# A change to a kernel

A Trainium2 kernel in Tile for eight cores. Each change is traced through the code before it is run; then its result is given, and at the end why.

## The inputs

From the reference program:

~~~python
D_MODEL = 1024
BATCH = 1
SEQ = 1024
DEPTH = 1
N_META = 16
CHUNK = 128
PAD = CHUNK - N_META
RET_HEADS = 4
RET_QK_DIM = 128
RET_V_DIM = 256
SWA_Q_HEADS = 16
SWA_KV_HEADS = 4
SWA_GROUP = SWA_Q_HEADS // SWA_KV_HEADS
SWA_HEAD_DIM = 64
SWA_WINDOW = 128
D_FF = 4 * D_MODEL
EPS = 1e-6
RET_QK_W = RET_HEADS * RET_QK_DIM
RET_V_W = RET_HEADS * RET_V_DIM
SWA_Q_W = SWA_Q_HEADS * SWA_HEAD_DIM
SWA_KV_W = SWA_KV_HEADS * SWA_HEAD_DIM
IN_SPLITS = (RET_QK_W, RET_QK_W, RET_V_W, RET_V_W, SWA_Q_W, SWA_KV_W, SWA_KV_W, D_MODEL, D_MODEL)
D_IN = 2 * RET_QK_W + 2 * RET_V_W + SWA_Q_W + 2 * SWA_KV_W + 2 * D_MODEL
kernel_name = 'hybrid_retention_swa_block'
_drawn_inputs = setup_float32
def setup_float32(seed: int = 0) -> dict:
    key = jax.random.key(0)
    ks = jax.random.split(key, 16)
    f = jnp.float32
    nrm = lambda k, shape, scale: jax.random.normal(k, shape, f) * scale
    return {
        'x': nrm(ks[0], (BATCH, SEQ, D_MODEL), 1.0),
        'meta_tokens': nrm(ks[1], (N_META, D_MODEL), 1.0),
        'mix_norm_g': 1.0 + nrm(ks[2], (DEPTH, D_MODEL), 0.02),
        'w_in': nrm(ks[3], (DEPTH, D_MODEL, D_IN), D_MODEL ** -0.5),
        'ret_norm_g': 1.0 + nrm(ks[4], (DEPTH, RET_HEADS, RET_V_DIM), 0.02),
        'q_norm_g': 1.0 + nrm(ks[5], (DEPTH, SWA_HEAD_DIM), 0.02),
        'k_norm_g': 1.0 + nrm(ks[6], (DEPTH, SWA_HEAD_DIM), 0.02),
        'sinks': nrm(ks[7], (DEPTH, SWA_Q_HEADS), 0.5),
        'w_ret_branch': nrm(ks[8], (DEPTH, RET_V_W, D_MODEL), RET_V_W ** -0.5),
        'w_swa_branch': nrm(ks[9], (DEPTH, SWA_Q_W, D_MODEL), SWA_Q_W ** -0.5),
        'w_out': nrm(ks[10], (DEPTH, D_MODEL, D_MODEL), D_MODEL ** -0.5),
        'mlp_norm_g': 1.0 + nrm(ks[11], (DEPTH, D_MODEL), 0.02),
        'w_up': nrm(ks[12], (DEPTH, D_MODEL, D_FF), D_MODEL ** -0.5),
        'w_down': nrm(ks[13], (DEPTH, D_FF, D_MODEL), D_FF ** -0.5),
    }
def setup_float32(seed=0):
    import zlib
    import numpy as np
    out = dict(_drawn_inputs(seed))
    spreads = {}
    factors = {'mix_norm_g': 3.69,
     'ret_norm_g': 8.0,
     'q_norm_g': 8.0,
     'k_norm_g': 8.0,
     'sinks': 8.0,
     'mlp_norm_g': 3.228}
    for name, (base, spread) in spreads.items():
        noise = np.random.default_rng([zlib.crc32(name.encode()), seed]).standard_normal(out[name].shape)
        drawn = base * np.exp(spread * noise) if base else spread * noise
        out[name] = __import__('jax').numpy.asarray(drawn.astype(out[name].dtype))
    for name, factor in factors.items():
        out[name] = (out[name] * factor).astype(out[name].dtype)
    return out
def setup_inputs():
    return {k: jnp.asarray(v).astype(jnp.bfloat16) for k, v in setup_float32(0).items()}
~~~

## The kernel

This version passes the check below. Parts that the changes do not touch are left out, as marked.

~~~python
import numpy as np
import ml_dtypes
import concourse.bass as bass
from concourse import mybir
F32 = mybir.dt.float32
BF = mybir.dt.bfloat16
ACTF = mybir.ActivationFunctionType
ALU = mybir.AluOpType
AX = mybir.AxisListType
D = 1024
EPS = 1e-6
RING = 12
GROUPS = [list(range(8))]
T0 = 504
C_VDEC, C_ODEC, C_FLAG, C_NSLOPE, C_HALO, C_MB = 0, 5, 9, 10, 14, 16
NC_TAB = C_MB + 256
def input_shard_spec():
    return {}
def _tables():
    tab = np.zeros((8, 128, NC_TAB), np.float64)
    i = np.arange(128)
    for c in range(8):
        p, j = c // 2, c % 2
        lg = np.log1p(-(2.0 ** (-5.0 - p)))
        for b in range(4):
            t = j * 512 + b * 128 + i
            tab[c, :, C_VDEC + b] = np.exp(-lg * (t - T0)) * 128.0**-0.5
            tab[c, :, C_ODEC + b] = 256 * EPS * np.exp(-2 * lg * (t - T0))
        if j == 0:
            tab[c, :16, C_VDEC + 4] = np.exp(-lg * (i[:16] - 16 - T0)) * 128.0**-0.5
        tab[c, :, C_FLAG] = j
        slopes = 2.0 ** (-8.0 * np.arange(1, 17) / 16)
        tab[c, :, C_NSLOPE : C_NSLOPE + 4] = -slopes[p * 4 : p * 4 + 4][None]
        tab[c, :, C_HALO] = -1e30 if j == 0 else 0.0
        mb = tab[c, :, C_MB:].reshape(128, 4, 4, 16)
# ... lines 36 to 50 left out
    return tab.astype(np.float32), dm.astype(np.float32), cb.astype(bf)
def kernel(tc, ins, outs):
# ... lines 53 to 66 left out
    with (
        tc.sbuf_pool(name="const", bufs=1) as cp,
        tc.sbuf_pool(name="work", bufs=2) as wp,
        tc.psum_pool(name="mm", bufs=3) as pm,
        tc.psum_pool(name="qk", bufs=2) as pq,
        tc.psum_pool(name="tr", bufs=2) as pt,
        tc.psum_pool(name="st", bufs=1) as ps,
    ):
# ... lines 75 to 77 left out
        def ring(nm):
            return wp.tile([128, 8, 512], BF, name=nm, tag="ring", bufs=RING)
        cb = cp.tile([128, 258], BF, name="cb")
        nc.sync.dma_start(out=cb[:], in_=cb_d[:, :])
        ident = cb[:, 0:128]
# ... lines 83 to 85 left out
        xt = [cp.tile([16 if t == 5 else 128, D], BF, name=f"xt{t}", tag=f"x{t}") for t in range(7)]
        def ldx(t, row):
            nc.sync.dma_start(out=xt[t][:], in_=x[bass.ds(row, 128), :])
# ... lines 89 to 91 left out
        nc.scalar.dma_start(out=xt[5][:], in_=meta[:, :])
# ... lines 93 to 99 left out
        wq = ring("wq")
        nc.sync.dma_start(out=wq[:, :, 128:384], in_=w_in[:, :, bass.ds(sp4 * 256 + 3072, 256)])
        nc.sync.dma_start(out=wq[:, :, 0:128], in_=w_in[:, :, bass.ds(sp4 * 128, 128)])
        wrg = ring("wrg")
        nc.sync.dma_start(out=wrg[:, :, 0:256], in_=w_in[:, :, bass.ds(sp4 * 256 + 2048, 256)])
        wgt = ring("wgt")
        for n in range(2):
            nc.sync.dma_start(
                out=wgt[:, :, n * 256 : n * 256 + 256], in_=w_in[:, :, bass.ds(sp4 * 256 + 4608 + n * 1024, 256)]
            )
        gpid = nc.gpsimd.partition_id()
        gp4 = gpid // 2
        tab = cp.tile([128, NC_TAB], F32, name="tab")
        nc.gpsimd.dma_start(out=tab[:], in_=tab_d[bass.ds(gpid, 1), :, :].rearrange("o p c -> p (o c)"))
        negh = cp.tile([128, 4], F32, name="negh")
        nc.gpsimd.memset(negh[:], -0.5)
        dist = cp.tile([128, 256], F32, name="dist")
        nc.gpsimd.dma_start(out=dist[:], in_=dm_d[:, :])
        sink_b = cp.tile([128, 4], BF, name="sink_b")
        nc.gpsimd.dma_start(out=sink_b[:], in_=ins["sinks"][0:1, bass.ds(gp4 * 4, 4)].to_broadcast([128, 4]))
        vec2 = cp.tile([12, 128], BF, name="vec2")
        nc.gpsimd.dma_start(out=vec2[0:8, :], in_=ins["mlp_norm_g"][0].rearrange("(k p) -> k p", p=128))
        nc.gpsimd.dma_start(out=vec2[8:10, :], in_=ins["ret_norm_g"][0, bass.ds(gp4, 1), :].rearrange("o (k p) -> (o k) p", p=128))
        for r, nm in ((10, "q_norm_g"), (11, "k_norm_g")):
            nc.gpsimd.dma_start(
                out=vec2[r : r + 1, :].rearrange("a (h d) -> a h d", h=2),
                in_=ins[nm][0:1, :].unsqueeze(1).to_broadcast([1, 2, 64]),
            )
        nc.gpsimd.dma_start(out=xt[6][0:64, :], in_=x[bass.ds(gpid * 64, 64), :])
        nc.gpsimd.dma_start(out=xt[6][64:128, :], in_=x[bass.ds(gpid * 64 + 512, 64), :])
        bulk = []
        def wpiece(nm, src):
            w = ring(nm)
            d = nc.sync.dma_start(out=w[:], in_=src)
            if len(bulk) >= 2:
                tc.add_manual_dep(
                    d.ins,
                    bulk[-2].ins.name,
                    mybir.DependencyInfo(mybir.DependencyClass.Sync, mybir.DependencyReason.DATA),
                    reason="bulk loads stay two deep",
                )
            bulk.append(d)
            return w
        half = lambda w, n: w[:, :, n * 512 : n * 512 + 512]
        wb = [[wpiece(f"w{b}{n}", half(w, n)) for n in range(2)] for b, w in (("r", w_r), ("s", w_s))]
        wo = [wpiece(f"wo{n}", half(w_o, n)) for n in range(2)]
        wu = [wpiece(f"wu{n}", half(w_u, n)) for n in range(8)]
        wd = [wpiece(f"wd{n}", w_d[:, (n % 4) * 8 : (n % 4) * 8 + 8, (n // 4) * 512 : (n // 4) * 512 + 512]) for n in range(8)]
        kT = cp.tile([128, 2, 656], BF, name="kT")
        nc.vector.memset(kT[:], 0.0)
        vmeta = cp.tile([128, 4, 64], BF, name="vmeta")
        nc.vector.memset(vmeta[:], 0.0)
        onesf = cp.tile([128, 128], F32, name="onesf")
        nc.vector.memset(onesf[:], 1.0)
        onesb = cp.tile([128, 1], BF, name="onesb")
        nc.vector.memset(onesb[:], 1.0)
        gm = cp.tile([128, 8], F32, name="gm")
        gv = cp.tile([128, 12], F32, name="gv")
        g_mix, g_mlp, g_ret = gm[:], gv[:, 0:8], gv[:, 8:10]
        xg = cp.tile([128, 8, 656], BF, name="xg", tag="xgt")
        xoT = cp.tile([128, 8, 128], BF, name="xoT")
        F7 = lambda nm: cp.tile([128, 7], F32, name=nm)
        ss, mse, rs, rs2, vsc, e64, eo, rsh, rs8 = (
            F7(n) for n in ("ss", "mse", "rs", "rs2", "vsc", "e64", "eo", "rsh", "rs8")
        )
        rows = lambda t: slice(0, 16 if t == 5 else 128)
        toks = lambda t: slice(t * 128, t * 128 + (16 if t == 5 else 128))
        def vec_cols(dst, src, n):
            vec_ps = pt.tile([128, n], BF, name="tr", tag="tr")
            nc.tensor.transpose(vec_ps[:], src[:], ident[0:n, 0:n])
            nc.vector.tensor_copy(dst, vec_ps[:])
        def rms_pow(o, a, e, n):
            nc.gpsimd.tensor_scalar(o, a, e, None, ALU.add)
            nc.gpsimd.tensor_tensor(o, o, n, ALU.pow)
        def prep(t):
            p, n = rows(t), rows(t).stop
            tp = pt.tile([128, 8, 128], BF, name="tr", tag="tr")
            for k in range(8):
                nc.tensor.transpose(tp[:, k, 0:n], xt[t][:, k * 128 : k * 128 + 128], ident[p, p])
            if t == 6:
# ... lines 180 to 194 stand in the diff
                nc.vector.reciprocal(rs2[p, c], mse[p, c])
            nc.vector.tensor_scalar(e64[p, c], mse[p, c], 64 * EPS, None, ALU.mult)
            if t != 4:
                vt = 4 if t == 5 else t
                nc.vector.tensor_tensor(vsc[p, c], rs2[p, c], tab[p, C_VDEC + vt : C_VDEC + vt + 1], ALU.mult)
        ktok, vtil, vsw, kn = {}, {}, {}, {}
        ssk = F7("ssk")
        rkn = F7("rkn")
# ... lines 203 to 217 stand in the diff
                ktok[t] = cp.tile([p.stop, 128], BF, name=f"ktok{t}")
                nc.scalar.copy(ktok[t][:], kp[p, 0:128])
                vtil[t] = cp.tile([p.stop, 256], BF, name=f"vtil{t}")
                nc.vector.tensor_scalar(vtil[t][:], kp[p, 128:384], vsc[p, c], None, ALU.mult)
            rms_pow(rkn[p, c], ssk[p, c], e64[p, c], negh[p, 0:1])
        def kv2(t):
            p, c = rows(t), slice(t, t + 1)
            kp = kps[t]
            vsw[t] = cp.tile([p.stop, 64], BF, name=f"vsw{t}")
            nc.vector.tensor_scalar(vsw[t][:], kp[p, 448:512], rs[p, c], None, ALU.mult)
            kn[t] = cp.tile([p.stop, 2, 64], BF, name=f"kn{t}")
            nc.vector.tensor_scalar(
                kn[t][:], kp[p, 384:448].unsqueeze(1).to_broadcast([p.stop, 2, 64]), rkn[p, c], None, ALU.mult
            )
        def s_update(t, n):
            nc.tensor.matmul(s_ps[:], lhsT=ktok[t][:], rhs=vtil[t][:], start=n == 0, stop=True, skip_group_check=True)
            nc.scalar.copy(s_loc[n][:], s_ps[:])
        gqk = cp.tile([128, 1], F32, name="gqk")
        sink = cp.tile([128, 4], F32, name="sink")
        bias = cp.tile([128, 4, 3, 128], F32, name="bias", tag="bias")
        def scales():
            nc.vector.tensor_scalar(rsh[:, 0:4], rs[:, 0:4], 0.5, None, ALU.mult)
            nc.vector.tensor_scalar(rs8[:, 0:4], rs[:, 0:4], 8.0, None, ALU.mult)
            nc.vector.tensor_tensor(eo[:, 0:4], mse[:, 0:4], tab[:, C_ODEC : C_ODEC + 4], ALU.mult)
            nc.vector.scalar_tensor_tensor(gqk[:], gv[:, 10:11], 8.0, gv[:, 11:12], ALU.mult, ALU.mult)
            nc.vector.tensor_copy(sink[:], sink_b[:])
        def biases():
            for h in range(4):
                nc.vector.tensor_scalar(
                    bias[:, h, 1:3, :],
                    dist[:].rearrange("p (a c) -> p a c", a=2),
                    tab[:, C_NSLOPE + h : C_NSLOPE + h + 1],
                    None,
                    ALU.mult,
                )
            nc.vector.tensor_scalar(bias[:, :, 0, :], bias[:, :, 1, :], tab[:, C_HALO : C_HALO + 1], None, ALU.add)
        qn, sqT, qps, rqs = {}, {}, {}, {}
        def qs(b):
            qp = pq.tile([128, 256], F32, name="qk", tag="qk") if b < 2 else pm.tile([128, 256], F32, name="mm", tag="mm")
            qps[b] = qp
            for k in range(8):
                nc.tensor.matmul(
                    qp[:], lhsT=xg[:, k, toks(b)], rhs=wq[:, k, 128:384], start=k == 0, stop=k == 7
                )
            sqj = wp.tile([128, 256], F32, name="sqj", tag="sqj")
            nc.scalar.activation(sqj[:], qp[:], ACTF.Square)
            ssq = wp.tile([128, 4], F32, name="ssq", tag="ssq")
            nc.vector.reduce_sum(ssq[:], sqj[:].rearrange("p (h d) -> p h d", h=4), axis=AX.X)
            rq = wp.tile([128, 4], F32, name="rq", tag="rq")
            rms_pow(rq[:], ssq[:], e64[:, b : b + 1], negh[:])
            rqs[b] = rq
        def qnorm(b):
            qn[b] = wp.tile([128, 4, 64], BF, name="qn", tag="qn")
            nc.vector.tensor_tensor(
                qn[b][:],
                qps[b][:].rearrange("p (h d) -> p h d", h=4),
                rqs[b][:].unsqueeze(2).to_broadcast([128, 4, 64]),
                ALU.mult,
            )
        def qt(b):
            tp = pt.tile([128, 2, 128], BF, name="tr", tag="tr")
            for f in range(2):
                nc.tensor.transpose(tp[:, f, :], qn[b][:].rearrange("p h d -> p (h d)")[:, f * 128 : f * 128 + 128], ident)
            sqT[b] = cp.tile([128, 2, 128], BF, name=f"sqT{b}")
            nc.scalar.copy(sqT[b][:], tp[:])
        def ktr():
            ktp = pt.tile([128, 656], BF, name="tr", tag="tr")
            for n, t in enumerate((4, 0, 1, 2, 3, 5)):
                m = rows(t).stop
# ... lines 287 to 376 stand in the diff
        scT = cp.tile([128, 4, 128], BF, name="scT")
        sg, yr_ = {}, {}
        s_in = cp.tile([128, 256], BF, name="s_in")
# ... lines 380 to 390 stand in the diff
                nc.tensor.transpose(krp[:, b * 128 : b * 128 + 128], ktok[b][:], ident)
            nc.scalar.copy(rkT[:], krp[:])
        def rscore():
            scp = pm.tile([128, 4, 128], F32, name="mm", tag="mm")
            for b in range(4):
# ... lines 396 to 411 stand in the diff
            nc.tensor.matmul(op[:], lhsT=rqT[:, s], rhs=s_in[:], start=False, stop=True)
            junk = wp.tile([128, 256], BF, name="junko", tag="junko")
            c = slice(b, b + 1)
# ... lines 415 to 420 stand in the diff
            s = slice(b * 128, b * 128 + 128)
            yp = pt.tile([128, 2, 128], BF, name="tr", tag="tr")
            for f in range(2):
                nc.tensor.transpose(yp[:, f, :], yr_[b][:, f * 128 : f * 128 + 128], ident)
            for f in range(2):
                nc.scalar.mul(yr_send[:, f, s], yp[:, f, :], g_ret[:, f : f + 1])
        rsb = cp.tile([128, 512], F32, name="rsb", tag="x5")
        tg_send = [cp.tile([128, 2, 512], BF, name=f"tg_send{br}", tag=f"x{2 + br}") for br in range(2)]
        def rowscale():
            dg = cp.tile([128, 4, 128], F32, name="dg", tag="x4")
            nc.vector.tensor_tensor(
                dg[:],
                ident.unsqueeze(1).to_broadcast([128, 4, 128]),
                rsh[:, 0:4].unsqueeze(2).to_broadcast([128, 4, 128]),
                ALU.mult,
            )
            rb_ps = pm.tile([128, 4, 128], F32, name="mm", tag="mm")
# ... lines 438 to 451 stand in the diff
        sched.__enter__()
        s_all = cp.tile([128, 8, 256], BF, name="s_all")
        yr_recv = cp.tile([128, 2, 512], BF, name="yr_recv")
        yw_recv = cp.tile([128, 2, 512], BF, name="yw_recv")
        tg_recv = [cp.tile([128, 2, 512], BF, name=f"tg_recv{br}") for br in range(2)]
        with tc.collective(
            replica_groups=GROUPS,
            shared_outs=[s_all[:], yr_recv[:], yw_recv[:], tg_recv[0][:], tg_recv[1][:]],
            sems=5,
        ) as cc:
            def a2a(i, dst, src):
                inc = cc.remote_dma_broadcast_einops(
                    dst[:], src[:], remote_sem=cc.sems[i], rearrange="R p f (S t) -> S p f (R t)"
# ... lines 465 to 539 stand in the diff
                s_all[:, bass.ds((vpid // 2) * 2, 1), :].rearrange("p o f -> p (o f)"),
                tab[:, C_FLAG : C_FLAG + 1],
# ... lines 542 to 568 stand in the diff
            nc.gpsimd.tensor_tensor(xg2[:], xoT[:], g_mlp.unsqueeze(2).to_broadcast([128, 8, 128]), ALU.mult)
            hg2 = cp.tile([128, 8], F32, name="hg2")
            nc.vector.tensor_scalar(hg2[:], g_mlp, 0.5, None, ALU.mult)
            mg = cp.tile([128, 8, 128], BF, name="mg", tag="x4")
            mr = cp.tile([128, 8, 128], F32, name="mr", tag="s_all2")
            for br, recv in ((0, yr_recv), (1, yw_recv)):
                for g in range(4):
                    bp = pm.tile([128, 2, 128], F32, name="mm", tag="mm")
                    for m in range(2):
                        for kk in range(8):
                            pr_, f = kk // 2, kk % 2
                            c0 = (g % 2) * 256 + m * 128
                            nc.tensor.matmul(
                                bp[:, m, :],
                                lhsT=wb[br][g // 2][:, kk, c0 : c0 + 128],
                                rhs=recv[:, f, pr_ * 128 : pr_ * 128 + 128],
                                start=kk == 0,
                                stop=kk == 7,
                            )
                    s = slice(g * 2, g * 2 + 2)
                    tgv = tg_recv[br][:, :, g * 128 : g * 128 + 128]
                    if br == 0:
                        nc.vector.scalar_tensor_tensor(mr[:, s, :], tgv, 1.0, bp[:], ALU.add, ALU.mult)
                    else:
                        t2 = wp.tile([128, 2, 128], F32, name="t2", tag="t2")
                        nc.vector.scalar_tensor_tensor(t2[:], tgv, 1.0, bp[:], ALU.add, ALU.mult)
                        nc.vector.tensor_tensor(mg[:, s, :], t2[:], mr[:, s, :], ALU.add)
            h1T = cp.tile([128, 8, 128], BF, name="h1T", tag="x0")
            h1g = cp.tile([128, 8, 128], BF, name="h1g", tag="x1")
            for g in range(4):
                hp_ = pm.tile([128, 2, 128], F32, name="mm", tag="mm")
                for m in range(2):
                    c0 = (g % 2) * 256 + m * 128
                    for k in range(8):
                        nc.tensor.matmul(
                            hp_[:, m, :], lhsT=wo[g // 2][:, k, c0 : c0 + 128], rhs=mg[:, k, :], start=k == 0, stop=k == 7
                        )
                for m in range(2):
                    mm_ = g * 2 + m
                    nc.vector.scalar_tensor_tensor(
                        h1g[:, mm_, :], hp_[:, m, :], hg2[:, mm_ : mm_ + 1], xg2[:, mm_, :], ALU.mult, ALU.add
                    )
                nc.vector.scalar_tensor_tensor(
# ... lines 612 to 621 stand in the diff
                        lhsT=wu[q][:, k, m * 128 : m * 128 + 128],
                        rhs=h1g[:, k, :],
                        start=k == 0,
                        stop=k == 7,
                    )
# ... lines 627 to 645 stand in the diff
        with tc.collective(replica_groups=GROUPS, shared_outs=[fallA[:], fallB[:]], sems=3) as cc2:
            for i, (fall, c0, w) in enumerate(((fallA, 0, 512), (fallB, 512, 256), (fallB, 768, 256))):
                n, o = c0 // 512, c0 % 512
                dp = pm.tile([128, w], F32, name="mm", tag="mm")
                for k in range(32):
                    nc.tensor.matmul(
                        dp[:], lhsT=uT[:, k, :], rhs=wd[n * 4 + k // 8][:, k % 8, o : o + w], start=k == 0, stop=k == 31
                    )
                fin = cp.tile([128, w], BF, name=f"fin{i}")
                nc.vector.scalar_tensor_tensor(fin[:], dp[:], rm[:], h1[:, c0 : c0 + w], ALU.mult, ALU.add)
                inc = cc2.remote_dma_broadcast_einops(
                    fall[:, :, o : o + w], fin[:], remote_sem=cc2.sems[i], repeat="R p f -> S p R f"
                )
                cc2.wait_inc(cc2.sems[i], inc, acquire=[fall[:, :, o : o + w]])
                for jj in range(2):
                    (nc.sync if jj == 0 else nc.scalar).dma_start(
                        out=ov[jj, :, :, c0 : c0 + w], in_=fall[jj * 64 : jj * 64 + 64, :, o : o + w]
                    )
        sched.__exit__(None, None, None)
~~~

## The check

Each version is built for the chip and then run in the instruction-level simulator with its race detector on. The run must end, and the outputs must be finite and agree with the reference within bounds. A version can fail by a data race, a semaphore race, a deadlock, NaN or inf, wrong values, a read of memory that it has not written, or a refusal by the build. The simulator fills memory that was never written with NaN and refuses most reads of bytes that still belong to an earlier tile. Tile gives a tile its slot at its first write; tiles of one tag take their slots in the order in which the code first writes them, while other ready work may be reordered; a deadlock over slots is found when the kernel is built.

## Change 1, to the kernel above

~~~diff
--- before.py
+++ after.py
@@ -180,15 +180,15 @@
                 nc.scalar.copy(xoT[:], tp[:])
                 return
             nc.vector.tensor_tensor(
-                xg[:, 0:5, toks(t)], tp[:, 0:5, 0:n], g_mix[:, 0:5].unsqueeze(2).to_broadcast([128, 5, n]), ALU.mult
-            )
-            for k in range(5, 8):
-                nc.scalar.mul(xg[:, k, toks(t)], tp[:, k, 0:n], g_mix[:, k : k + 1])
-        def xsq(t):
+                xg[:, :, toks(t)], tp[:, :, 0:n], g_mix.unsqueeze(2).to_broadcast([128, 8, n]), ALU.mult
+            )
+        def xsqA(t):
+            p = rows(t)
+            junk = wp.tile([128, D], BF, name="junk", tag="z")
+            nc.scalar.activation(junk[p, :], xt[t][:], ACTF.Square, accum_out=ss[p, t : t + 1])
+        def xsqD(t):
             p = rows(t)
             c = slice(t, t + 1)
-            junk = wp.tile([128, D], BF, name="junk", tag="z")
-            nc.scalar.activation(junk[p, :], xt[t][:], ACTF.Square, accum_out=ss[p, c])
             nc.vector.tensor_scalar(mse[p, c], ss[p, c], 1.0 / D, EPS, ALU.mult, ALU.add)
             nc.gpsimd.tensor_tensor(rs[p, c], mse[p, c], negh[p, 0:1], ALU.pow)
             if t != 4:
@@ -203,15 +203,19 @@
         s_ps = ps.tile([128, 256], F32, name="s_ps", tag="st")
         s_loc = [cp.tile([128, 256], BF, name=f"s_loc{b}") for b in range(5)]
         kps = {}
-        def kv(t):
-            p, c = rows(t), slice(t, t + 1)
-            kp = pm.tile([128, 512], F32, name="mm", tag="mm")
-            kps[t] = kp
-            for lo, hi in ((384, 512),) if t == 4 else ((128, 384), (0, 128), (384, 512)):
+        def kvm(t, parts=((128, 384), (0, 128), (384, 512))):
+            p = rows(t)
+            if t not in kps:
+                kps[t] = pm.tile([128, 512], F32, name="mm", tag="mm")
+            kp = kps[t]
+            for lo, hi in parts:
                 for k in range(8):
                     nc.tensor.matmul(
                         kp[p, lo:hi], lhsT=xg[:, k, toks(t)], rhs=wkv[:, k, lo:hi], start=k == 0, stop=k == 7
                     )
+        def kve(t):
+            p, c = rows(t), slice(t, t + 1)
+            kp = kps[t]
             junk = wp.tile([128, 64], BF, name="junkk", tag="junkk")
             nc.scalar.activation(junk[p, :], kp[p, 384:448], ACTF.Square, accum_out=ssk[p, c])
             if t != 4:
@@ -287,90 +291,112 @@
                 nc.tensor.transpose(ktp[:, n * 128 : n * 128 + m], kn[t][:].rearrange("p a b -> p (a b)"), ident[0:m, 0:m])
             nc.vector.tensor_scalar(kT[0:64, 0, :], ktp[0:64, :], gqk[0:64, :], None, ALU.mult)
             nc.vector.tensor_scalar(kT[64:128, 1, :], ktp[64:128, :], gqk[64:128, :], None, ALU.mult)
-        sc_, pr_, den_, nm_, yw_ = {}, {}, {}, {}, {}
         yw_send = cp.tile([128, 2, 512], BF, name="yw_send", tag="x1")
+        smeta = cp.tile([128, 16, 16], F32, name="smeta")
+        negm0 = cp.tile([128, 16], F32, name="negm0")
+        W = [{} for _ in range(4)]
+        def metas():
+            smp = ps.tile([128, 16, 16], F32, name="smp", tag="st")
+            for b in range(4):
+                for h in range(4):
+                    nc.tensor.matmul(
+                        smp[:, b * 4 + h, :], lhsT=sqT[b][:, h // 2, :], rhs=kT[:, h % 2, 640:656], start=True, stop=True
+                    )
+            nc.vector.tensor_tensor(
+                smeta[:], smp[:], tab[:, C_MB : C_MB + 256].rearrange("p (a m) -> p a m", m=16), ALU.add
+            )
+            nc.vector.tensor_reduce(negm0[:], smeta[:], AX.X, ALU.max, negate=True)
         def QK(b):
-            smp = ps.tile([128, 4, 16], F32, name="smp", tag="st")
-            for h in range(4):
-                nc.tensor.matmul(
-                    smp[:, h, :], lhsT=sqT[b][:, h // 2, :], rhs=kT[:, h % 2, 640:656], start=True, stop=True
-                )
-            qks = []
+            w = W[b]
+            w["qk"] = []
             for hp in range(2):
                 qk = pq.tile([128, 2, 256], F32, name="qk", tag="qk")
-                qks.append(qk)
+                w["qk"].append(qk)
                 for hh in range(2):
                     nc.tensor.matmul(
                         qk[:, hh, :], lhsT=sqT[b][:, hp, :], rhs=kT[:, hh, b * 128 : b * 128 + 256], start=True, stop=True
                     )
-            sc = wp.tile([128, 4, 272], F32, name="sc", tag="sc")
-            m0 = wp.tile([128, 4], F32, name="m0", tag="m0")
-            mx = wp.tile([128, 4], F32, name="mx", tag="mx")
-            nm = wp.tile([128, 4], F32, name="nm", tag="nm")
-            es = wp.tile([128, 4], F32, name="es", tag="es")
-            nc.vector.tensor_tensor(
-                sc[:, :, 0:16],
-                smp[:],
-                tab[:, C_MB + b * 64 : C_MB + b * 64 + 64].rearrange("p (h m) -> p h m", h=4),
-                ALU.add,
-            )
-            nc.vector.reduce_max(m0[:], sc[:, :, 0:16], axis=AX.X)
-            nc.vector.tensor_tensor(m0[:], m0[:], sink[:], ALU.max)
-            for h in range(4):
+            w["sc"] = wp.tile([128, 4, 272], F32, name="sc", tag="sc")
+            for nm in ("mx", "nm", "es", "den"):
+                w[nm] = wp.tile([128, 4], F32, name=nm, tag=nm)
+            w["pr"] = wp.tile([128, 4, 272], BF, name="pr", tag="pr")
+        def meta_cols(b):
+            nc.gpsimd.tensor_copy(W[b]["sc"][:, :, 0:16], smeta[:, b * 4 : b * 4 + 4, :])
+        def scores(b, hp):
+            w = W[b]
+            for hh in range(2):
+                h = hp * 2 + hh
                 nc.vector.tensor_tensor_reduce(
-                    sc[:, h, 16:272].rearrange("p (a c) -> p a c", a=2),
-                    qks[h // 2][:, h % 2, :].rearrange("p (a c) -> p a c", a=2),
+                    w["sc"][:, h, 16:272].rearrange("p (a c) -> p a c", a=2),
+                    w["qk"][hp][:, hh, :].rearrange("p (a c) -> p a c", a=2),
                     bias[:, h, 0:3:2, :] if b == 0 else bias[:, h, 1:3, :],
                     1.0,
-                    m0[:, h : h + 1],
+                    sink[:, h : h + 1],
                     ALU.add,
                     ALU.max,
-                    mx[:, h : h + 1],
-                )
-            nc.vector.tensor_scalar(nm[:], mx[:], -1.0, None, ALU.mult)
-            nc.vector.tensor_tensor(es[:], sink[:], mx[:], ALU.subtract)
-            den = wp.tile([128, 4], F32, name="den", tag="den")
-            pr = wp.tile([128, 4, 272], BF, name="pr", tag="pr")
-            for h in range(4):
+                    w["mx"][:, h : h + 1],
+                )
+            if b > 0:
+                negmax(b, hp)
+        def negmax(b, hp):
+            w = W[b]
+            c = slice(hp * 2, hp * 2 + 2)
+            nc.vector.scalar_tensor_tensor(
+                w["nm"][:, c], w["mx"][:, c], -1.0, negm0[:, b * 4 + hp * 2 : b * 4 + hp * 2 + 2], ALU.mult, ALU.min
+            )
+        def exps(b, hp):
+            w = W[b]
+            for h in (hp * 2, hp * 2 + 1):
                 nc.scalar.activation(
-                    pr[:, h, :], sc[:, h, :], ACTF.Exp, bias=nm[:, h : h + 1], accum_out=den[:, h : h + 1]
-                )
-            nc.scalar.activation(es[:], es[:], ACTF.Exp)
-            prm = wp.tile([128, 4, 32], BF, name="prm", tag="prm")
-            nc.gpsimd.tensor_copy(prm[:], pr[:, :, 0:32])
-            nc.gpsimd.tensor_tensor(den[:], den[:], es[:], ALU.add)
-            pr_[b] = (pr, prm, den)
-        pT_ = {}
+                    w["pr"][:, h, :], w["sc"][:, h, :], ACTF.Exp, bias=w["nm"][:, h : h + 1], accum_out=w["den"][:, h : h + 1]
+                )
+            if hp == 1:
+                nc.gpsimd.tensor_tensor(w["es"][:], sink[:], w["nm"][:], ALU.add)
+                nc.scalar.activation(w["es"][:], w["es"][:], ACTF.Exp)
+                w["prm"] = wp.tile([128, 4, 32], BF, name="prm", tag="prm")
+                nc.gpsimd.tensor_copy(w["prm"][:], w["pr"][:, :, 0:32])
+                nc.gpsimd.tensor_tensor(w["den"][:], w["den"][:], w["es"][:], ALU.add)
         def PT(b):
-            pr, prm, den = pr_[b]
-            pp = pt.tile([128, 4, 2, 128], BF, name="tr", tag="tr")
+            w = W[b]
+            w["pp"] = pt.tile([128, 4, 2, 128], BF, name="tr", tag="tr")
             for h in range(4):
                 for kk in range(2):
-                    nc.tensor.transpose(pp[:, h, kk, :], pr[:, h, 16 + kk * 128 : 144 + kk * 128], ident)
-            pmt = pt.tile([128, 128], BF, name="tr", tag="tr")
-            nc.tensor.transpose(pmt[:], prm[:].rearrange("p h m -> p (h m)"), ident)
-            pT = wp.tile([128, 4, 2, 128], BF, name="pT", tag="pT")
-            pmT = wp.tile([128, 128], BF, name="pmT", tag="pmT")
-            nc.vector.tensor_copy(pT[:], pp[:])
-            nc.scalar.copy(pmT[:], pmt[:])
-            nc.vector.reciprocal(den[:], den[:])
-            pT_[b] = (pT, pmT)
+                    nc.tensor.transpose(w["pp"][:, h, kk, :], w["pr"][:, h, 16 + kk * 128 : 144 + kk * 128], ident)
+            w["pmt"] = pt.tile([128, 128], BF, name="tr", tag="tr")
+            nc.tensor.transpose(w["pmt"][:], w["prm"][:].rearrange("p h m -> p (h m)"), ident)
+        def PTe(b):
+            w = W[b]
+            w["pT"] = wp.tile([128, 4, 2, 128], BF, name="pT", tag="pT")
+            w["pmT"] = wp.tile([128, 128], BF, name="pmT", tag="pmT")
+            nc.vector.tensor_copy(w["pT"][:], w["pp"][:])
+            nc.scalar.copy(w["pmT"][:], w["pmt"][:])
         def PV(b):
-            pT, pmT = pT_[b]
-            den = pr_[b][2]
+            w = W[b]
             yo = pm.tile([128, 4, 64], F32, name="mm", tag="mm")
+            w["yo"] = yo
+            for h in range(4):
+                nc.tensor.matmul(
+                    yo[:, h, :], lhsT=w["pT"][:, h, 0, :], rhs=vsw[4 if b == 0 else b - 1][:], start=h == 0, stop=False
+                )
+                nc.tensor.matmul(yo[:, h, :], lhsT=w["pT"][:, h, 1, :], rhs=vsw[b][:], start=False, stop=False)
             nc.tensor.matmul(
-                yo[:].rearrange("p h d -> p (h d)"), lhsT=pmT[:], rhs=vmeta[:].rearrange("p h d -> p (h d)"), start=True, stop=False
-            )
-            for h in range(4):
-                nc.tensor.matmul(yo[:, h, :], lhsT=pT[:, h, 0, :], rhs=vsw[4 if b == 0 else b - 1][:], start=False, stop=False)
-                nc.tensor.matmul(yo[:, h, :], lhsT=pT[:, h, 1, :], rhs=vsw[b][:], start=False, stop=h == 3)
-            yw_[b] = wp.tile([128, 4, 64], BF, name="yw", tag="yw")
-            nc.vector.tensor_tensor(yw_[b][:], yo[:], den[:].unsqueeze(2).to_broadcast([128, 4, 64]), ALU.mult)
+                yo[:].rearrange("p h d -> p (h d)"),
+                lhsT=w["pmT"][:],
+                rhs=vmeta[:].rearrange("p h d -> p (h d)"),
+                start=False,
+                stop=True,
+            )
+        def PVe(b):
+            w = W[b]
+            nc.vector.reciprocal(w["den"][:], w["den"][:])
+            w["yw"] = wp.tile([128, 4, 64], BF, name="yw", tag="yw")
+            nc.vector.tensor_tensor(w["yw"][:], w["yo"][:], w["den"][:].unsqueeze(2).to_broadcast([128, 4, 64]), ALU.mult)
         def YT(b):
             ywp = pt.tile([128, 2, 128], BF, name="tr", tag="tr")
             for f in range(2):
-                nc.tensor.transpose(ywp[:, f, :], yw_[b][:].rearrange("p h d -> p (h d)")[:, f * 128 : f * 128 + 128], ident)
+                nc.tensor.transpose(
+                    ywp[:, f, :], W[b]["yw"][:].rearrange("p h d -> p (h d)")[:, f * 128 : f * 128 + 128], ident
+                )
             nc.scalar.copy(yw_send[:, :, b * 128 : b * 128 + 128], ywp[:])
         rqT = cp.tile([128, 512], BF, name="rqT")
         rkT = cp.tile([128, 512], BF, name="rkT")
@@ -380,11 +406,14 @@
         sso = F7("sso")
         rso = F7("rso")
         yr_send = cp.tile([128, 2, 512], BF, name="yr_send", tag="x0")
-        def rq_proj():
-            qp = pm.tile([128, 512], F32, name="mm", tag="mm")
-            for k in range(8):
-                nc.tensor.matmul(qp[:], lhsT=wq[:, k, 0:128], rhs=xg[:, k, 0:512], start=k == 0, stop=k == 7)
-            nc.scalar.copy(rqT[:], qp[:])
+        rqp = []
+        def rq_proj(half):
+            if half == 0:
+                rqp.append(pm.tile([128, 512], F32, name="mm", tag="mm"))
+            for k in range(half * 4, half * 4 + 4):
+                nc.tensor.matmul(rqp[0][:], lhsT=wq[:, k, 0:128], rhs=xg[:, k, 0:512], start=k == 0, stop=k == 7)
+            if half == 1:
+                nc.scalar.copy(rqT[:], rqp[0][:])
         def rk_tr():
             krp = pt.tile([128, 512], BF, name="tr", tag="tr")
             for b in range(4):
@@ -396,16 +425,21 @@
                 s = slice(b * 128, b * 128 + 128)
                 nc.tensor.matmul(scp[:, b, :], lhsT=rkT[:, s], rhs=rqT[:, s], start=True, stop=True)
             nc.vector.tensor_tensor(scT[:], scp[:], cmask.unsqueeze(1).to_broadcast([128, 4, 128]), ALU.mult)
+        gps = {}
         def rg(b):
             gp = pm.tile([128, 256], F32, name="mm", tag="mm")
+            gps[b] = gp
             for k in range(8):
                 nc.tensor.matmul(gp[:], lhsT=xg[:, k, toks(b)], rhs=wrg[:, k, 0:256], start=k == 0, stop=k == 7)
+        def rge(b):
+            gp = gps[b]
             th = wp.tile([128, 256], BF, name="th", tag="th")
             nc.scalar.activation(th[:], gp[:], ACTF.Tanh, scale=rsh[:, b : b + 1])
             sg[b] = cp.tile([128, 256], BF, name=f"sg{b}")
             nc.vector.scalar_tensor_tensor(sg[b][:], th[:], 1.0, gp[:], ALU.add, ALU.mult)
         def ro(b):
             op = pm.tile([128, 256], F32, name="mm", tag="mm")
+            gps[b] = op
             s = slice(b * 128, b * 128 + 128)
             nc.tensor.matmul(op[:], lhsT=scT[:, b, :], rhs=vtil[b][:], start=True, stop=False)
             nc.tensor.matmul(op[:], lhsT=rqT[:, s], rhs=s_loc[b][:], start=False, stop=False)
@@ -415,6 +449,8 @@
             nc.scalar.activation(junk[:], op[:], ACTF.Square, accum_out=sso[:, c])
             rms_pow(rso[:, c], sso[:, c], eo[:, c], negh[:, 0:1])
             nc.gpsimd.tensor_tensor(rso[:, c], rso[:, c], rs8[:, c], ALU.mult)
+        def roe(b):
+            op, c = gps[b], slice(b, b + 1)
             yr_[b] = wp.tile([128, 256], BF, name="yr", tag="yr")
             nc.vector.scalar_tensor_tensor(yr_[b][:], op[:], rso[:, c], sg[b][:], ALU.mult, ALU.mult)
         def roT(b):
@@ -438,14 +474,17 @@
             for b in range(4):
                 nc.tensor.matmul(rb_ps[:, b, :], lhsT=onesf[:], rhs=dg[:, b, :], start=True, stop=True)
             nc.scalar.copy(rsb[:], rb_ps[:].rearrange("p a b -> p (a b)"))
-        def gate(m):
-            gp = pm.tile([128, 512], F32, name="mm", tag="mm")
-            for k in range(8):
+        def gate(m, half):
+            if half == 0:
+                gps["g", m] = pm.tile([128, 512], F32, name="mm", tag="mm")
+            gp = gps["g", m]
+            for k in range(half * 4, half * 4 + 4):
                 nc.tensor.matmul(
                     gp[:], lhsT=wgt[:, k, m * 128 : m * 128 + 128], rhs=xg[:, k, 0:512], start=k == 0, stop=k == 7
                 )
+        def gatee(m):
             z = wp.tile([128, 512], F32, name="z", tag="z")
-            nc.vector.tensor_tensor(z[:], gp[:], rsb[:], ALU.mult)
+            nc.vector.tensor_tensor(z[:], gps["g", m][:], rsb[:], ALU.mult)
             nc.scalar.activation(tg_send[m // 2][:, m % 2, :], z[:], ACTF.Tanh)
         ET = mybir.EngineType
         sched = tc.manual_schedule(engines={ET.PE, ET.DVE, ET.Activation, ET.Pool})
@@ -465,75 +504,112 @@
                 )
                 cc.wait_inc(cc.sems[i], inc, acquire=[dst[:]])
             vec_cols(gm[:], vec, 8)
+            xsqA(0)
             prep(0)
-            xsq(0)
+            xsqA(5)
             prep(5)
-            xsq(5)
-            kv(0)
+            xsqD(0)
+            kvm(0, ((128, 384), (0, 128)))
+            xsqA(1)
             prep(1)
+            xsqD(5)
+            kvm(0, ((384, 512),))
+            kve(0)
+            xsqA(2)
+            kvm(5)
+            xsqD(1)
+            kv2(0)
+            kve(5)
+            prep(2)
+            xsqD(2)
+            xsqA(3)
+            kvm(1)
             biases()
-            xsq(1)
-            kv(5)
-            kv2(0)
+            kve(1)
+            kv2(5)
             s_update(5, 0)
-            prep(2)
-            xsq(2)
-            kv(1)
-            kv2(5)
             s_update(0, 1)
             prep(3)
-            xsq(3)
-            kv(2)
+            xsqD(3)
+            xsqA(4)
+            kvm(2)
+            kve(2)
             kv2(1)
             s_update(1, 2)
             prep(4)
-            xsq(4)
-            kv(3)
+            xsqD(4)
+            kvm(3)
+            kve(3)
             kv2(2)
             s_update(2, 3)
             vec_cols(gv[:], vec2, 12)
-            kv(4)
+            kvm(4, ((384, 512),))
+            kve(4)
             kv2(3)
+            qs(0)
             s_update(3, 4)
+            kv2(4)
+            scales()
             for h in range(4):
                 nc.gpsimd.tensor_copy(vmeta[h * 32 : h * 32 + 16, h, :], vsw[5][:])
-            scales()
-            qs(0)
-            kv2(4)
             inc = cc.remote_dma_broadcast_einops(
                 s_all[:], s_loc[4][:], remote_sem=cc.sems[0], repeat="R p f -> S p R f"
             )
             cc.wait_inc(cc.sems[0], inc, acquire=[s_all[:]])
             qs(1)
-            qnorm(0)
             ktr()
             qs(2)
-            qnorm(1)
+            qnorm(0)
             qt(0)
             qs(3)
+            qnorm(1)
+            qt(1)
+            rq_proj(0)
+            QK(0)
             qnorm(2)
-            qt(1)
-            QK(0)
-            rq_proj()
+            qt(2)
+            scores(0, 0)
+            rq_proj(1)
             qnorm(3)
-            qt(2)
+            qt(3)
+            scores(0, 1)
+            metas()
+            meta_cols(0)
+            negmax(0, 0)
+            negmax(0, 1)
             rk_tr()
-            qt(3)
+            exps(0, 0)
+            rg(0)
+            exps(0, 1)
+            rge(0)
+            PT(0)
             QK(1)
+            meta_cols(1)
+            PTe(0)
+            scores(1, 0)
             rscore()
-            PT(0)
-            rg(0)
             PV(0)
+            exps(1, 0)
+            PVe(0)
+            scores(1, 1)
+            rg(1)
+            exps(1, 1)
+            rge(1)
+            YT(0)
+            rg(2)
+            PT(1)
             QK(2)
-            rg(1)
-            YT(0)
-            PT(1)
-            rg(2)
+            meta_cols(2)
+            PTe(1)
+            scores(2, 0)
             PV(1)
-            QK(3)
+            exps(2, 0)
+            PVe(1)
+            rge(2)
+            scores(2, 1)
             rg(3)
+            exps(2, 1)
             YT(1)
-            PT(2)
             vpid = nc.vector.partition_id()
             nc.vector.tensor_scalar(
                 s_in[:],
@@ -542,27 +618,51 @@
                 None,
                 ALU.mult,
             )
+            rge(3)
             ro(0)
+            PT(2)
+            QK(3)
+            meta_cols(3)
+            PTe(2)
+            scores(3, 0)
             ro(1)
             PV(2)
+            exps(3, 0)
+            roe(0)
+            PVe(2)
+            scores(3, 1)
             roT(0)
+            rowscale()
+            roe(1)
+            exps(3, 1)
+            roT(1)
+            YT(2)
             ro(2)
-            YT(2)
             PT(3)
-            roT(1)
+            PTe(3)
+            gate(0, 0)
+            roe(2)
+            PV(3)
+            PVe(3)
+            gate(0, 1)
+            YT(3)
+            a2a(2, yw_recv, yw_send)
             ro(3)
-            PV(3)
-            rowscale()
+            gatee(0)
             roT(2)
+            roe(3)
+            gate(1, 0)
             roT(3)
             a2a(1, yr_recv, yr_send)
-            YT(3)
-            a2a(2, yw_recv, yw_send)
-            gate(0)
-            gate(1)
+            gate(1, 1)
+            gatee(1)
             a2a(3, tg_recv[0], tg_send[0])
-            gate(2)
-            gate(3)
+            gate(2, 0)
+            gate(2, 1)
+            gatee(2)
+            gate(3, 0)
+            gate(3, 1)
+            gatee(3)
             a2a(4, tg_recv[1], tg_send[1])
             prep(6)
             xg2 = cp.tile([128, 8, 128], F32, name="xg2", tag="bias")
@@ -612,10 +712,12 @@
                     h1T[:, g * 2 : g * 2 + 2, :], hp_[:], 0.5, xoT[:, g * 2 : g * 2 + 2, :], ALU.mult, ALU.add
                 )
         uT = cp.tile([128, 32, 128], BF, name="uT", tag="xgt")
+        h2 = cp.tile([128, 8, 128], BF, name="h2", tag="x2")
+        rm = cp.tile([128, 1], F32, name="rm")
+        h1 = cp.tile([128, D], BF, name="h1", tag="x3")
         for q in range(8):
             up = pm.tile([128, 4, 128], F32, name="mm", tag="mm")
             for m in range(4):
-                ft = q * 4 + m
                 for k in range(8):
                     nc.tensor.matmul(
                         up[:, m, :],
@@ -627,19 +729,19 @@
             ur = wp.tile([128, 4, 128], BF, name="ur", tag="th")
             nc.scalar.activation(ur[:], up[:], ACTF.Relu)
             nc.vector.tensor_tensor(uT[:, q * 4 : q * 4 + 4, :], ur[:], ur[:], ALU.mult)
-        h2 = cp.tile([128, 8, 128], BF, name="h2", tag="x2")
-        nc.scalar.activation(h2[:], h1T[:], ACTF.Square)
-        ssp = pm.tile([128, 1], F32, name="mm", tag="mm")
-        for k in range(8):
-            nc.tensor.matmul(ssp[:], lhsT=h2[:, k, :], rhs=onesb[:], start=k == 0, stop=k == 7)
-        rm = cp.tile([128, 1], F32, name="rm")
-        nc.vector.tensor_scalar(rm[:], ssp[:], 1.0 / D, EPS, ALU.mult, ALU.add)
-        nc.vector.reciprocal(rm[:], rm[:])
-        htp = pt.tile([128, 8, 128], BF, name="tr", tag="tr")
-        for k in range(8):
-            nc.tensor.transpose(htp[:, k, :], h1T[:, k, :], ident)
-        h1 = cp.tile([128, D], BF, name="h1", tag="x3")
-        nc.scalar.copy(h1[:], htp[:].rearrange("p a b -> p (a b)"))
+            if q == 1:
+                nc.scalar.activation(h2[:], h1T[:], ACTF.Square)
+            if q == 3:
+                ssp = ps.tile([128, 1], F32, name="ssp", tag="st")
+                for k in range(8):
+                    nc.tensor.matmul(ssp[:], lhsT=h2[:, k, :], rhs=onesb[:], start=k == 0, stop=k == 7)
+                nc.vector.tensor_scalar(rm[:], ssp[:], 1.0 / D, EPS, ALU.mult, ALU.add)
+                nc.vector.reciprocal(rm[:], rm[:])
+            if q == 4:
+                htp = pt.tile([128, 8, 128], BF, name="tr", tag="tr")
+                for k in range(8):
+                    nc.tensor.transpose(htp[:, k, :], h1T[:, k, :], ident)
+                nc.scalar.copy(h1[:], htp[:].rearrange("p a b -> p (a b)"))
         ov = out[0].rearrange("(j r t) d -> j t r d", j=2, r=8)
         fallA = ring("fallA")
         fallB = ring("fallB")
~~~

### Trace

1. Hunks in diff order.
   - `prep`/`xsq`: the xg evacuation becomes one DVE op. `xsq` splits into `xsqA` (ACT, tag z) and `xsqD`.
   - `kv` splits into `kvm` (PE, tag mm) and `kve`.
   - Attention: one `metas()` (tag st, new `smeta`, `negm0`), `QK`, `meta_cols`, `scores`, `negmax`, `exps`, `PT`/`PTe`, `PV`/`PVe`, `YT`, with state in `W[b]`.
   - `rq_proj(half)`, `rg`/`rge`, `ro`/`roe`, and `gate(m, half)`/`gatee`, with tiles kept in `gps`/`rqp`.
   - The main schedule is rewritten; a2a(2) now comes before a2a(1).
   - Tail: `h2`, `ssp` (now tag st), `rm`, `htp` and `h1` move into the q loop; `ft` is removed.

2. Prep. `g_mix.unsqueeze(2).to_broadcast([128, 8, n])` matches `tp[:, :, 0:n]`. For t=5, n=16 and toks is 640:656, the end of xg. One PSUM input and one SBUF input are legal on DVE. Each `xsqD(t)` follows its `xsqA(t)`. `kve(0)` needs vsc[0] and e64[0] from `xsqD(0)`, which precedes it; `xsqD(5)` precedes `kve(5)`. This closes.

3. `kvm(0)` is called twice. `if t not in kps` keeps one tile. The second call's group at 384:512 has start=True, which clears the whole bank's bits but no data, as the Trainium skill's PSUM page states. The groups at 128:384 and 0:128 are already finished, so nothing is lost.

4. Does tag mm (3 banks) ever need a bank whose last reader stands later?
   - kps 0, 5, 1 take three. kps2 needs kps0's release at `kv2(0)`, earlier. kps3 needs `kv2(5)`, kps4 needs `kv2(1)`, both earlier.
   - qs(2), qs(3) and rq_proj need `kv2(2)`, `kv2(3)`, `kv2(4)`: all earlier.
   - rg(0) needs qnorm(2), rscore needs qnorm(3), PV(0) needs the rqT copy. rg(1) needs rge(0), rg(2) needs the scT op, PV(1) needs PVe(0), rg(3) needs rge(1).
   - ro(0) needs PVe(1), ro(1) needs rge(2), PV(2) needs rge(3), rowscale needs roe(0), ro(2) needs PVe(2), gate(0) needs roe(1).
   - PV(3) needs the rsb copy, ro(3) needs roe(2), gate(1) needs PVe(3). All earlier in the list, so no cycle here.

5. Tags qk and tr. QK(0) takes two banks after qnorm(0) and qnorm(1). QK(1) follows scores(0,1), QK(2) follows scores(1,1), QK(3) follows scores(2,1). PT(b) takes both tr banks; PTe(b) empties both before the next transpose (YT, roT). Tag st goes s_ps, then smp, then ssp. The last s_ps read is in `s_update(3, 4)`, before metas. No cycle.

6. Work tags with two slots: does `rq` fit? The order is qs(0), qs(1), ktr, qs(2), qnorm(0). The third rq is first written on Pool in qs(2), while rq[0] is still to be read by qnorm(0) on DVE. So Pool must wait for a DVE instruction written later. DVE's own queue holds qs(2)'s reduce_sum and then qnorm(0). The reduce needs Square and the matmul into a free mm bank; qnorm(0) needs rq[0] and qps[0]. Neither needs rq[2]. DVE therefore advances and frees the slot. qs(3) against qnorm(1) has the same shape. Under per-engine order this is a stall, not a cycle. A build that allocated strictly in whole-program order would deadlock, but ring loads such as `wd` likewise wait for slots released by code far below, so slot waits on later code do resolve, at least for the sync queue. This stays a small residual risk.

7. The other work tags. sc[2] is first written by meta_cols(2), after exps(0,1). pr[2] in exps(2,0) follows PT(0) and the prm copy. den[2] there follows PVe(0), which reads den[0] last; den[3] follows PVe(1). pT[2] follows PV(0). yw[2] follows YT(0), and yw[3] follows YT(1). yr: roe(2) follows roT(0) and roe(3) follows roT(1). All close.

8. Softmax arithmetic. `mx` starts from sink and covers the 256 windowed scores. negm0 is minus the meta maximum, because of negate=True. `min(-mx, negm0)` equals minus the largest of all, so nm matches the old value. es = sink + nm, which is the old sink − mx. smeta row b*4+h matches the old `C_MB + b * 64` slice with h stride 16. For b=0, `negmax(0, …)` runs after metas; for b>0 it runs inside scores. meta_cols(b) fills sc 0:16 before exps(b). Each byte of sc is written before Exp reads it.

9. In the new attention helpers gpsimd touches only smeta, sc, es, sink, nm, den, pr and prm, all SBUF. `tensor_reduce(negm0[:], smeta[:], AX.X, ALU.max, negate=True)` passes its axis and op by position; the signature is not printed, so this is a modest build risk.

10. PV's new flags. h=0's first matmul has `start=h == 0`, which clears the bits of the whole bank across all four quadrants. For h=1..3 the first matmul has start=False, finds clear bits and overwrites its 64 columns; the second adds. The closing meta matmul covers all 256 columns with bits set and adds. This is the skill's idiom of first_mm on the first matmul only. As for the group check that s_update skips: the earlier PV closed a 256-column group with a stop on h=3's 64 columns, so a bank-wide group agrees with both forms. Values are right.

11. Split groups. rq_proj(0) and (1) surround QK(0) and transposes, which lie in qk and tr banks. gate(0,0) and (0,1) surround PV(3) in another mm bank. No other start touches the open bank. `half` is a local parameter, and the lambda of that name had its last use earlier.

12. `gps[b]` is reused: rg(b) stores gp and ro(b) then stores op. rge(3) comes before ro(0), so every rge reads gp and every roe reads op. roT(b) always follows roe(b).

13. Collectives. yw_send is complete at YT(3) before a2a(2), yr_send at roT(3) before a2a(1), and the tg halves at gatee(1) and gatee(3). Each a2a keeps its own `cc.sems[i]` and dst, so the swap cannot let one increment meet another's wait. If the wait holds Pool before ro(3)'s rms_pow, no peer's yw send depends on that op, so all cores proceed.

14. Tail. h1T is complete before q=0. h2 (x2) is written at q=1, after the tg_send[0] send; ssp at q=3 reads it; h1 (x3) is filled at q=4. rm and h1 exist before fin. uT on xgt follows the last gate read of xg. `ft` has no remaining printed use.

15. Space. smeta (1024 B per partition) and negm0 (64 B) are the growth, and the m0 tag goes. This is small.

16. Weighing. No fault is certain on any schedule. The riskiest new access is rq[2]'s slot, closed by qnorm(0) depending only on earlier Pool and PE work; after it comes the positional tensor_reduce call. The forecast is that the version passes, with a slot deadlock as the likeliest alternative.

Verdict before the run: it passes the check (chance of passing: 80 in 100).

### Result

The version passed the check.

## Why change 1 passed

A near version deadlocked:

~~~text
concourse.bass_interp.DeadlockException: Deadlock detected!
Tile wu5_183 (needed by I-184, InstDMACopy from kernel.py::133) is waiting for a slot of tag 'ring' of pool 'work' (bufs=12); all of that tag's slots are held by wgt_141, wo0_169, wo1_171, wr0_161, wr1_163, ws0_165, ws1_167, wu0_173, wu1_175, wu2_177, wu3_179, wu4_181.
Tile mm_1073 (needed by I-1074, InstMatmult from kernel.py::374) is waiting for a slot of tag 'mm' (without tag= or offset=, a tile's tag is its name) of pool 'mm' (bufs=3); all of that tag's slots are held by mm_1013, mm_1051, mm_1060.
If the tiles on a line above must be live at the same time, raise bufs= for their tag or give some of them another tag.
[cut]
~~~

From that version to this one:

~~~diff
--- before.py
+++ after.py
@@ -337,4 +337,8 @@
                     w["mx"][:, h : h + 1],
                 )
+            if b > 0:
+                negmax(b, hp)
+        def negmax(b, hp):
+            w = W[b]
             c = slice(hp * 2, hp * 2 + 2)
             nc.vector.scalar_tensor_tensor(
@@ -572,4 +576,6 @@
             metas()
             meta_cols(0)
+            negmax(0, 0)
+            negmax(0, 1)
             rk_tr()
             exps(0, 0)
@@ -627,26 +633,26 @@
             scores(3, 1)
             roT(0)
-            gate(0, 0)
+            rowscale()
             roe(1)
             exps(3, 1)
             roT(1)
             YT(2)
+            ro(2)
+            PT(3)
+            PTe(3)
+            gate(0, 0)
+            roe(2)
+            PV(3)
+            PVe(3)
             gate(0, 1)
-            PT(3)
-            ro(2)
-            ro(3)
-            PTe(3)
-            PV(3)
-            rowscale()
-            PVe(3)
             YT(3)
             a2a(2, yw_recv, yw_send)
-            roe(2)
+            ro(3)
+            gatee(0)
+            roT(2)
             roe(3)
-            roT(2)
+            gate(1, 0)
             roT(3)
             a2a(1, yr_recv, yr_send)
-            gatee(0)
-            gate(1, 0)
             gate(1, 1)
             gatee(1)
~~~

The place where the near version broke is the three-slot tag `mm` around `PV(3)`, under a manual order per engine for PE, DVE, Activation and Pool.

In the near version `gate(0, 0)`, `ro(2)` and `ro(3)` each take a slot, then `PV(3)` asks for a fourth. Their last readers, `gatee(0)`, `roe(2)` and `roe(3)`, all follow `PVe(3)` on DVE. `PVe(3)` reads the tile that `PV(3)` must write, so PE and DVE wait on each other. The message bears this out: line 374 of that version is the first matmul in `PV`, and `mm_1073` waits while `mm_1013`, `mm_1051` and `mm_1060` hold the tag. Counting tiles and instructions from gate 0 at 1013 puts `ro(2)` at 1051, `ro(3)` at 1060 and the `PV(3)` tile at 1073. The waiting `ring` load is a consequence: every listed holder's last reader comes after `PV(3)` in the order of PE.

This version writes `roe(2)` before `PV(3)`, moves `ro(3)` after `PVe(3)`, and moves `rowscale()` ahead of `ro(2)` and `gate(0, 0)`. `PV(3)` then reuses the slot that `rowscale` emptied through the `rsb` copy, and `ro(3)` reuses that of `ro(2)`. The `negmax` lines of the diff mend a separate matter: in the near version `scores(0, 0)` and `scores(0, 1)` read `negm0` before `metas()` writes it.

The deciding rule, from the code and the message: a slot's last reader must not depend, by data or by an engine's fixed order, on an instruction that needs the tag's next tile, unless another slot of the tag comes free.

On a chip. No chip run of this version is shown, and a pass in the simulator leaves that open.

The trace in hindsight. Step 4 decided it: recounted over three slots, `PV(3)` needs the `rsb` copy, `ro(3)` needs `roe(2)` and `gate(1)` needs `PVe(3)`, each written earlier. The near version lacks the first of these, a slot for `PV(3)` emptied by earlier code. Step 16 named the `rq` slot as riskiest; the near run shows the tighter place was `mm` at `PV(3)`, which step 4 had closed. The pass settles the doubts in step 6 about slot waits on later code, in step 9 about the positional `tensor_reduce` arguments, and in step 10 about the group check. The conditional wait on Pool in step 13 does not arise, because `cc.wait_inc` by default executes nothing and holds no engine.

To carry over. When a manual per-engine schedule splits producers from their evacuations, list every tile of a PSUM tag in write order and check, slot by slot, that the last reader of the tile being replaced does not sit behind a consumer of the new tile.
